# A change to a kernel

A Trainium2 kernel in raw Bass. Each change is traced through the code before it is run; then its result is given, and at the end why.

## The inputs

From the reference program:

~~~python
D_MODEL = 1024
BATCH = 1
SEQ = 128
DEPTH = 2
DEC_BATCH = 1
DEC_SEQ = 256
PAST_LEN = 128
GRID_W = 64
CHUNK = 128
Q_BLOCK = 128
EPS = 1e-6
H_SSD = 8
P_SSD = 64
D_SSD = H_SSD * P_SSD
G_SSD = 2
N_SSD = 64
CONV_W = 5
CONV_DIM = D_SSD + 2 * G_SSD * N_SSD
SSD_PROJ = D_SSD + CONV_DIM + 2 * H_SSD
H_RET = 4
DK_RET = 64
DV_RET = 64
D_RET = H_RET * DV_RET
RET_PROJ = 2 * H_RET * DK_RET + 2 * H_RET * DV_RET
H_MLA = 4
Q_RANK = 256
KV_RANK = 128
NOPE_DIM = 64
ROPE_DIM = 32
V_DIM = 64
D_MLA = H_MLA * V_DIM
MLA_PROJ = Q_RANK + KV_RANK + ROPE_DIM
ROPE_BASE = 10000.0
D_MIX = D_SSD + D_RET + D_MLA
D_IN = SSD_PROJ + RET_PROJ + MLA_PROJ
D_FF = -(-8 * D_MODEL // (3 * 256)) * 256
kernel_name = 'hybrid_ssd_retention_mla_diffusion_step'
~~~

The reference program's inputs, by name, type and shape:

~~~text
x_prompt: float32 [1, 128, 1024]
x_sample: float32 [1, 256, 1024]
c: float32 [1, 1024]
state_ssd: float32 [1, 2, 2, 8, 64, 64]
state_ret: float32 [1, 2, 2, 4, 64, 64]
cache_mla_ckv: float32 [1, 2, 128, 128]
cache_mla_krope: float32 [1, 2, 128, 32]
c_ctx: float32 [1024]
w_ada: float32 [2, 1024, 6144]
b_ada: float32 [2, 6144]
norm1_w: float32 [2, 1024]
w_in: float32 [2, 1024, 2736]
ssd_conv_w: float32 [2, 5, 768]
ssd_conv_b: float32 [2, 768]
ssd_dt_bias: float32 [2, 2, 8]
ssd_A_log: float32 [2, 2, 8]
ssd_D: float32 [2, 8]
ssd_norm_w: float32 [2, 512]
ret_decay_logit: float32 [2, 2, 4]
ret_gn_w: float32 [2, 256]
mla_q_norm_w: float32 [2, 256]
mla_w_uq: float32 [2, 256, 384]
mla_kv_norm_w: float32 [2, 128]
mla_w_ukv: float32 [2, 128, 512]
w_out: float32 [2, 1024, 1024]
norm2_w: float32 [2, 1024]
ffn_w1: float32 [2, 1024, 5632]
ffn_w2: float32 [2, 2816, 1024]
final_norm_w: float32 [1024]
~~~

## The kernel

This version passes the check below. Parts that the changes do not touch are left out, as marked.

~~~python
from contextlib import ExitStack
import numpy as np
import concourse.bass as bass
from concourse import mybir
F32 = mybir.dt.float32
F32R = mybir.dt.float32r
BF16 = mybir.dt.bfloat16
ALU = mybir.AluOpType
ACT = mybir.ActivationFunctionType
AX_X = mybir.AxisListType.X
P = 128
D = 1024
KD = D // P
DEPTH = 2
CTX, LAT = 128, 256
T = CTX + LAT
# ... lines 17 to 20 left out
RANKQ, RANKKV, ROPE, NOPE = 256, 128, 32, 64
DFF = 2816
KF = DFF // P
# ... lines 24 to 26 left out
PADT = T + 8
CONVT = T + 4
CS = (0, 132, 260)
LATC = CS[1]
BLK = KD * 2 * P
N_WIN, N_WOUT, N_F1, N_F2 = 11, 4, KF, 2 * KD
CKV_BLOCK, SIDE = 7, ROPE + 16
# ... lines 34 to 36 left out
TB = T + 2
FFN = N_WIN + N_WOUT
DOWN = FFN + N_F1
PART_TILES = 8
# ... lines 41 to 54 left out
(K_ID, K_ONE, K_EPS, K_BADA, K_FN, K_COND, K_N1, K_SUM, EARLY) = columns(P, P, 1, DEPTH * 48, KD, 2 * KD, DEPTH * KD, 2)
(K_U, K_L, K_SU, K_SL, K_BD, K_PF, K_PB, K_IP, K_IB, K_COS, K_SIN, K_PERM, K_PC, K_SEL, CONSTW) = \
    [EARLY + w for w in columns(*[P] * 9, LAT, LAT, NOPE + ROPE, 2, HS)]
U_RQ, U_RK, U_RV, U_MQ, U_CKV, U_KR, U_Z, U_G = 0, 2, 4, 6, 8, 9, 10, 14
KR0 = NOPE
CUMR = (0, 64, 96)
# ... lines 61 to 66 left out
def program(nc, x_d, const_d, small_d, win_d, wdt_d, wout_d, wf1_d, wf2_d, wada0_d, wada_d, y_d, sssd_d, sret_d, ckv_d, kr_d):
    with ExitStack() as ctx:
        def sb(name, shape, dt=F32, stack=ctx):
            return stack.enter_context(nc.sbuf_tensor(name, shape, dt))
        def sem(name):
            return ctx.enter_context(nc.semaphore(name))
# ... lines 73 to 81 left out
        x_in0 = sem("x_in0")
# ... lines 83 to 87 left out
        w_used = sem("w_used")
        dt_hi = sem("dt_hi")
        dt_split = sem("dt_split")
        kr_in = sem("kr_in")
        dt_used = sem("dt_used")
# ... lines 93 to 99 stand in the diff
        ada_used = sem("ada_used")
        ada_out = sem("ada_out")
        ada_tr = sem("ada_tr")
# ... lines 103 to 121 left out
        gsq_ready = sem("gsq_ready")
        ms_ready = sem("ms_ready")
        ln_ready = sem("ln_ready")
# ... lines 125 to 130 stand in the diff
        u_ready = sem("u_ready")
        up_raw = sem("up_raw")
        pads_zeroed = sem("pads_zeroed")
        conv_ready = sem("conv_ready")
        v_ready = sem("v_ready")
        dt_taken = sem("dt_taken")
# ... lines 137 to 206 left out
        dve_step = sem("dve_step")
# ... lines 208 to 212 left out
        h_hi, h_lo = sb("h_hi", [P, KD, TB], F32R), sb("h_lo", [P, KD, TB], F32R)
        shifted = sb("shifted", [P, 2, 2, 2])
# ... lines 215 to 223 left out
        modl = sb("modl", [P, 48, 2])
        sel = sb("sel", [P, HS], BF16)
        nv, ny, nt = (sb(n, [P, 2, T]) for n in ("nv", "ny", "nt"))
        with ExitStack() as place:
            mix_b = sb("mix_b", [P, KW2 + 2, T], F32R, place)
        upad = sb("upad", [P, 6, PADT])
        dt_stage = nt[:, 1, 0:KD * SIDE]
        ps = ctx.enter_context(nc.psum_tensor("ps", [P, 8, 512], F32))
# ... lines 232 to 234 left out
        with ExitStack() as region:
            sq = sb("sq", [P, KD, T], F32, region)
# ... lines 237 to 300 left out
        def cc(k, n=P):
            return const[:, k:k + n]
# ... lines 303 to 306 left out
        def over(ap, n):
            return ap.unsqueeze(1).to_broadcast([ap.shape[0], n, ap.shape[1]])
        ident, ones = cc(K_ID), cc(K_ONE)
        tri = (cc(K_U), cc(K_L))
        after = (cc(K_SL), cc(K_SU))
        eps = cc(K_EPS, 1)
        STATE_JOBS = ((0, 0), (0, 1), (1, 0), (2, 1))
        def slot(L, n):
# ... lines 315 to 320 stand in the diff
        block = ctx.enter_context(nc.Block())
        @block.sync
        def _(sp):
# ... lines 324 to 328 left out
            def load_w(L, n, src, width=BLK, i=0, per=0):
                j = slot(L, n)
                sp.wait_ge(w_split, i * per + (L * NB + n + 1))
                sp.dma_start(stage[:, j, 0:width], src).then_inc(stage_in[j], 16)
# ... lines 333 to 339 left out
            for L in range(DEPTH):
# ... lines 341 to 366 left out
                sp.wait_ge(kr_in, L + 1)
                sp.dma_start(ckv_d[L], ck[:, 0:CTX]).then_inc(stored, 16)
                sp.dma_start(kr_d[L], u[KR0:KR0 + ROPE, U_KR, 0:CTX]).then_inc(stored, 16)
# ... lines 370 to 381 left out
                for t in range(3 - 2 * L):
                    load_up(t + L * 2 + N_F1 // 2 - 4)
                    sp.wait_ge(rstd_ready, L * RSTD + 6)
# ... lines 385 to 390 left out
            for k in range(0, KD, 2):
                sp.wait_ge(y_ready, k + 2)
                sp.dma_start(y_d[:, k:k + 2, :], sq[:, k:k + 2, :]).then_inc(stored, 16)
            sp.wait_ge(stored, 16 * (4 * DEPTH + KD // 2))
        @block.tensor
        def _(pe):
            mm, tp = nc.tensor.matmul, nc.tensor.transpose
# ... lines 398 to 408 left out
            def wide_block(L, n, b, i=0, width=TB, beside=None, tiles=2):
                w_ready(L, n, i, 2)
                for s in range(tiles):
                    for k in range(KD):
                        last = split_mm(ps[:, b + s, 0:width], wtile(slot(L, n), tiles * k + s), hk(k, width), k, KD)
                        if beside and (s, k) == (1, 1):
                            beside()
                last.then_inc(w_used, 1)
# ... lines 417 to 429 left out
            def sum_squares(summed, total, squared, newest):
# ... lines 431 to 433 left out
                mm(ps[:, 7, 0:T], ones, newest, start=False, stop=True).then_inc(ms_ready, 1)
            pe.sem_inc(w_used, 2)
            pe.sem_inc(ada_used, 4)
            pe.sem_inc(ada_tr, 1)
            def dt_tile(L, k, width):
                pe.wait_ge(h_ready, L * 16 + k + 1)
                cols = slice(k * SIDE, (k + 1) * SIDE)
                last = split_mm(ps[0:SIDE, 6, 0:width], (dthi[:, cols], dtlo[:, cols]), hk(k, width), k, KD)
                if k == KD - 1:
                    last.then_inc(dt_used, 1)
            def win_tile(L, n, k, width):
                for s in range(2):
                    last = split_mm(ps[:, bank(n) + s, 0:width], wtile(slot(L, n), 2 * k + s), hk(k, width), k, KD)
                if k == KD - 1:
# ... lines 448 to 455 stand in the diff
            pe.wait_ge(zeroed, 2)
            idle_products(8)
            pe.wait_ge(const_in, 16)
            for k in range(KD // 2):
                pe.wait_ge(sq0_pairs, k + 1)
                last = mm(ps[:, 7, 0:T], ones, sq[:, k, :], start=(k == 0), stop=(k == KD // 2 - 1))
            last.then_inc(ms_ready, 1)
            pe.wait_ge(cond_ready, 1)
            def ada0_chunk(m):
# ... lines 465 to 468 left out
                for k in range(KD):
                    j = k % 4
                    last = mm(ps[j * CW:(j + 1) * CW, 4, half], cond[:, k, :], ada0[m][:, k, :], start=(k < 4), stop=(k >= 4))
                    if k == 3:
                        last.then_inc(ada_used, 1)
# ... lines 474 to 483 stand in the diff
            def turn_dt(L):
                pe.wait_ge(dt_taken, L + 1)
                for c in range(NCH):
                    last = tp(ps[:, 5, c * 16:c * 16 + 16], nt[ROPE:SIDE, 0, c * P:c * P + P],
                              const[ROPE:SIDE, K_ID + ROPE:K_ID + SIDE])
                last.then_inc(dt_tr, 1)
            for m in range(2):
                ada0_chunk(m)
                idle_products(1)
                ada0_sum(m)
                idle_products(1)
# ... lines 495 to 517 stand in the diff
                    w_ready(L, 0)
                    for k in range(KD):
                        dt_tile(L, k, TB)
                        win_tile(L, 0, k, TB)
                        if k == 4:
                            sum_squares(L * 12, ny[:, 1, :], L * 16, nv[:, 1, :])
# ... lines 524 to 531 left out
                pe.wait_ge(kr_in, L + 1)
# ... lines 533 to 550 left out
                def turn_values(c, bank):
                    for t in range(4):
                        last = tp(ps[:, bank, t * P:t * P + P], v[:, t, CS[c]:CS[c] + P], ident)
                    last.then_inc(tr_ps, 1)
# ... lines 555 to 561 stand in the diff
                pe.wait_ge(v_ready, L * 6 + 6)
                for c in range(NCH):
                    last = tp(ps[:, 5, P + c * P:P + c * P + P], v[:, 4, CS[c]:CS[c] + P], ident)
                last.then_inc(tr_ps, 1)
                pe.wait_ge(tr_ready, L * 4 + 3)
                ada_turn(L * TURNS + 1, bank=7)
                pe.wait_ge(tr_ready, L * 4 + 4)
                for s, (c, d) in enumerate(STATE_JOBS):
                    pe.wait_ge(vte_ready, L * 4 + s + 1)
                    for g in range(2):
                        last = mm(ps[d * 64:d * 64 + 64, 6 - s // 2 * 2, g * 256:g * 256 + 256],
                                  bt[:, c, g * 64:g * 64 + 64], vte[s][:, g * 256:g * 256 + 256], start=True, stop=True)
# ... lines 574 to 580 stand in the diff
                        last = mm(ps[:, 3, t0:t1], ones, part_sq, start=True, stop=True)
                    last.then_inc(ms_ready, 1)
                pe.wait_ge(cumt_ready, L * 2 + 2)
                pe.wait_ge(sel_ready, 1)
                pe.wait_ge(mod_ready, L * TURNS + 3)
                for c in range(NCH):
                    for g in range(2):
# ... lines 588 to 606 left out
                        if q == 5:
# ... lines 608 to 610 left out
                            pe.wait_ge(u_ready, L * N_WIN + 6)
# ... lines 612 to 683 left out
                pe.wait_ge(u_ready, L * N_WIN + N_WIN)
# ... lines 685 to 712 left out
                for hp in range(2):
                    c0 = C_UKV + hp * 128
                    mm(ps[:, 2 + hp, 0:512], small[:, c0:c0 + 128], ck[:, 0:512], start=True, stop=True).then_inc(k_ps, 1)
# ... lines 716 to 721 left out
                pe.wait_ge(rstd_ready, L * RSTD + 4)
# ... lines 723 to 739 left out
                def wout_tile(half, m, b):
# ... lines 741 to 745 left out
                    last.then_inc(w_used if m % 4 == 3 else wo_ps, 1)
                def wout_part(m, k0, k1):
# ... lines 748 to 750 left out
                    if k1 == KW2:
                        last.then_inc(w_used if m % 4 == 3 else wo_ps, 1)
# ... lines 753 to 815 left out
                for k in range(KD):
                    pe.wait_ge(h_ready, L * 16 + KD + k + 1)
# ... lines 818 to 821 left out
                last.then_inc(w_used, 1)
# ... lines 823 to 841 left out
                def ffn_down(i, m, first=False):
                    pe.wait_ge(x_ready, L * 24 + i * 2 + (2 * KD + m))
                    for j in range(2):
# ... lines 845 to 850 left out
                        last.then_inc(w_used, 1)
# ... lines 852 to 859 left out
        def _(act):
            f = nc.scalar.activation
            def split_hi(L, n, width=BLK, i=0, per=0):
                g = L * NB + n
                act.wait_ge(w_used, i * per + (g + 1))
                act.wait_ge(stage_in[g % 2], i * (8 * per) + 16 * (g // 2 + 1))
                f(whi[:, g % 2, 0:width], stage[:, g % 2, 0:width], ACT.Copy).then_inc(w_hi, 1)
            def split_dt(L):
                act.wait_ge(dt_in, L * 16 + 16)
                act.wait_ge(dt_used, L)
                f(dthi[:], dt_stage, ACT.Copy).then_inc(dt_hi, 1)
            def rstd(val, src, width, inv):
                act.wait_ge(ms_ready, val)
                act.wait_ge(rstd_ready, val)
                y = ny[:, 0:width, :]
                f(y, src, ACT.Ln, bias=eps, scale=inv).then_inc(ln_ready, 1)
                act.wait_ge(ln_ready, val)
                f(y, y, ACT.Exp, scale=-0.5).then_inc(y0_ready, 1)
            def square(k):
                f(sq[:, k, :], x[:, k, :], ACT.Square).then_inc(sq_ready, 1)
            def shifts_high(b):
                f(h_hi[:, :, T:TB], modl[:, b:b + KD, :], ACT.Copy).then_inc(shift_hi, 1)
            def scaled_high(k, a):
                for st, t0, t1 in streams:
                    last = f(h_hi[:, k, t0:t1], x[:, k, t0:t1], ACT.Copy, scale=modl[:, a + k, st:st + 1])
                last.then_inc(h_hi_ready, 1)
            def ffn_tile(L, i, j, width):
# ... lines 887 to 893 left out
                f(hid_hi[:, bass.ds(i * 2 + j, 1), :], (ny, nt)[j][:, 1:2, :], ACT.Copy).then_inc(hid_hi_ready, 1)
            def mix_high(L, k, src):
                if k < 6:
                    act.wait_ge(mix_src, L * 6 + k + 1)
                f(mix_t[k][0], src, ACT.Copy).then_inc(mix_hi, 1)
            def use_exp_and_ln():
                nc.scalar.preload_act_table_set("natural_log_exp_and_others")
            act.dma_start(x[:, 0:KD // 2, :], x_d[:, 0:KD // 2, :]).then_inc(x_in0, 16)
# ... lines 902 to 909 left out
            f(cond[:, :, 0:2], cc(K_COND, 2 * KD).rearrange("p (k s) -> p k s", s=2), ACT.Silu).then_inc(cond_ready, 1)
            act.wait_ge(x_in1, 16)
            for k in range(KD // 2, KD):
                f(sq[:, k, :], x[:, k, :], ACT.Square).then_inc(sq0_ready, 1)
            use_exp_and_ln()
# ... lines 915 to 923 stand in the diff
                if L:
                    rstd(L * RSTD + 1, ps[:, 7:8, 0:T], 1, 1.0 / D)
                def silu_channels(t):
                    act.wait_ge(conv_ready, L * 6 + t + 1)
                    f(v[:, t, :], v[:, t, :], ACT.Silu, bias=sc(C_CB + t)).then_inc(v_ready, 1)
                def split_next(n):
# ... lines 930 to 955 stand in the diff
                                o = (2, LATC + 2 - CTX)[st]
                                dst = upad[:, 2 * n + a, t0 + o:t1 + o]
                            else:
# ... lines 959 to 988 stand in the diff
                f(cum[:].rearrange("p d c h -> p (d c h)"), ps[:, 5, 0:48], ACT.Copy).then_inc(cum_ready, 1)
                f(tedt[:].rearrange("p d c h -> p (d c h)"), ps[:, 5, 48:96], ACT.Exp).then_inc(cum_ready, 1)
                f(cd[:], ps[:, 5, 96:96 + HS], ACT.Exp).then_inc(cum_ready, 1)
                act.wait_ge(cumt_ps, L + 1)
                f(cumt[:], cum_rows, ACT.Copy).then_inc(cumt_hi, 1)
                win_out(2)
                split_next(2)
# ... lines 996 to 1010 stand in the diff
                f(xt[:, 2, :], ps[:, 0, :], ACT.Copy).then_inc(tr_ready, 1)
                act.wait_ge(tr_ps, L * 4 + 4)
                f(bt[:].rearrange("p c n -> p (c n)"), ps[:, 5, P:P + T], ACT.Copy).then_inc(tr_ready, 1)
                use_exp_and_ln()
                act.wait_ge(v_ready, L * 6 + 6)
                for g in range(2):
                    rows = slice(g * 64, g * 64 + 64)
                    for half in range(2):
                        f(cstack[half * 64:half * 64 + 64, g, :], v[rows, 5, CS[1]:CS[1] + LAT], ACT.Copy).then_inc(cc_ready, 1)
                for c in range(NCH):
                    for g in range(2):
# ... lines 1022 to 1033 left out
                        if q == 3:
                            act.wait_ge(u_ready, L * N_WIN + 8)
# ... lines 1036 to 1038 left out
                            for part_sq, t0, t1 in lat_sq:
                                f(part_sq, u[:, U_CKV, t0:t1], ACT.Square).then_inc(gsq_ready, 1)
                        if q == 4:
                            act.wait_ge(ms_ready, L * RSTD + 2)
                            act.wait_ge(rstd_ready, L * RSTD + 2)
# ... lines 1044 to 1047 left out
                        if q == 5:
                            for cr in range(NCH - 1):
                                act.wait_ge(kv_ps, L * 3 + cr + 1)
                                f(kvt[:, cr, :], ps[:, 5 + cr, :], ACT.Copy).then_inc(kv_ready, 1)
# ... lines 1052 to 1054 left out
                            f(kvt[:, NCH - 1, :], ps[:, 5 + NCH - 1, :], ACT.Copy).then_inc(kv_ready, 1)
# ... lines 1056 to 1068 left out
                act.wait_ge(u_ready, L * N_WIN + N_WIN - 1)
                f(u[:, U_Z:U_Z + 4, :], u[:, U_Z:U_Z + 4, :], ACT.Silu).then_inc(gates_ready, 1)
                def take_query(h):
                    act.wait_ge(q_ps, L * HM + h + 1)
                    f(qh[0:96, h, :], ps[0:96, h % 2, 0:T], ACT.Copy).then_inc(q_taken, 1)
                take_query(0)
                take_query(1)
                act.wait_ge(u_ready, L * N_WIN + N_WIN)
# ... lines 1077 to 1079 left out
                f(ck[:, P:2 * P], sc(C_CKV, P), ACT.Copy).then_inc(ck_ready, 1)
                act.wait_ge(kr_in, L + 1)
                f(kr[rrow, 0:CTX], u[rrow, U_KR, 0:CTX], ACT.Copy).then_inc(kr_ready, 1)
                f(kr[rrow, CTX:2 * P], small[rrow, C_KR:C_KR + P], ACT.Copy).then_inc(kr_ready, 1)
                act.wait_ge(ssd_gated, L * 2 + 2)
                act.wait_ge(w_used, L * NB + N_WIN + 2)
# ... lines 1086 to 1092 left out
                for h in range(HM):
                    act.wait_ge(k_ps, L * 2 + h // 2 + 1)
                    f(kh[0:64, h, :], ps[h % 2 * 64:h % 2 * 64 + 64, 2 + h // 2, 0:512], ACT.Copy).then_inc(k_ready, 1)
                for kt in range(4):
                    act.wait_ge(vm_ps, L * 4 + kt + 1)
                    f(vm[:, kt, :], ps[:, 2 if kt % 2 else 7, 0:256], ACT.Copy).then_inc(vm_ready, 1)
                act.wait_ge(centred, L + 1)
                f(ry2[:], ry[:], ACT.Square).then_inc(gsq_ready, 1)
                act.wait_ge(w_used, L * NB + N_WIN + 2)
# ... lines 1102 to 1104 left out
                for i in range(NATT + 2):
# ... lines 1106 to 1112 left out
                    if i >= 2:
# ... lines 1114 to 1118 left out
                        f(pt[:, a % 4 // 2, a % 2, 0:nk * P], ps[:, 2 + a % 2, 0:nk * P], ACT.Copy).then_inc(pt_ready, 1)
# ... lines 1120 to 1146 left out
                def down_square(t):
# ... lines 1148 to 1152 left out
                    f(nv[:, t % 2, :], x[:, t, :], ACT.Square).then_inc(sq_ready, 1)
                use_exp_and_ln()
                if L + 1 < DEPTH:
                    act.wait_ge(fact1, 2)
                    act.wait_ge(w_used, L * NB + DOWN + 2)
# ... lines 1158 to 1169 left out
        def _(dve):
            steps = [0]
            tt, ts, stt = nc.vector.tensor_tensor, nc.vector.tensor_scalar, nc.vector.scalar_tensor_tensor
            def step(ins):
                steps[0] += 1
                ins.then_inc(dve_step, 1)
                dve.wait_ge(dve_step, steps[0])
            def split_lo(L, n, width=BLK, i=0, per=0):
                g = L * NB + n
                dve.wait_ge(w_hi, i * per + (g + 1))
                tt(wlo[:, g % 2, 0:width], stage[:, g % 2, 0:width], whi[:, g % 2, 0:width].bitcast(F32), ALU.subtract)\
                    .then_inc(w_split, 1)
            def split_dt(L):
                dve.wait_ge(dt_hi, L + 1)
                tt(dtlo[:], dt_stage, dthi[:].bitcast(F32), ALU.subtract).then_inc(dt_split, 1)
# ... lines 1185 to 1187 left out
            def ada_mod(turn, p, w=1, bank=4):
                dve.wait_ge(ada_tr, turn + 1)
                for half in range(w):
                    for st in range(2):
                        t0 = (p + half) * PART_TILES
# ... lines 1193 to 1197 left out
            def rstd(val, src, width, inv):
                n, y, t = nv[:, 0:width, :], ny[:, 0:width, :], nt[:, 0:width, :]
                dve.wait_ge(ln_ready, val)
                ts(n, src, -0.5 * inv, -0.5 * EPS, ALU.mult, ALU.add)
                dve.wait_ge(y0_ready, val)
                step(tt(t, y, y, ALU.mult))
                step(tt(t, t, n, ALU.mult))
                stt(n, t, 1.5, y, ALU.add, ALU.mult).then_inc(rstd_ready, 1)
                dve.wait_ge(rstd_ready, val + 1)
            def shifts_low(b, n):
                dve.wait_ge(shift_hi, n)
                tt(h_lo[:, :, T:TB], modl[:, b:b + KD, :], h_hi[:, :, T:TB].bitcast(F32), ALU.subtract)
            def scaled_low(n, k, a):
                dve.wait_ge(h_hi_ready, n)
                for st, t0, t1 in streams:
                    last = stt(h_lo[:, k, t0:t1], x[:, k, t0:t1], modl[:, a + k, st:st + 1], h_hi[:, k, t0:t1].bitcast(F32),
                               ALU.mult, ALU.subtract)
                last.then_inc(h_ready, 1)
            def shifted_from(p, b, tiles=2):
                nc.vector.tensor_copy(shifted[:, p, 0:tiles], ps[:, b:b + tiles, T:TB])
            def mix_low(L, k, src):
                dve.wait_ge(mix_hi, L * KD + k + 1)
                tt(mix_t[k][1], src, mix_t[k][0].bitcast(F32), ALU.subtract).then_inc(mix_ready, 1)
# ... lines 1221 to 1226 left out
            def wout_residual(L, half, m, bank):
                if m % 4 == 3:
                    dve.wait_ge(w_used, L * NB + N_WIN + 2 * half + m // 4 + 3)
# ... lines 1230 to 1232 left out
            def mixer_gates(L):
                dve.wait_ge(mod_ready, L * TURNS + 3)
                nc.vector.tensor_copy(modl[:, 16:24, :], mod[:, base(L, 16), :]).then_inc(gate1_ready, 1)
# ... lines 1236 to 1239 left out
            nc.vector.memset(upad[:], 0.0).then_inc(zeroed, 1)
# ... lines 1241 to 1244 left out
            dve.sem_inc(rstd_ready, 1)
            dve.sem_inc(w_split, 2)
            dve.sem_inc(up_raw, 2)
            dve.wait_ge(x_in0, 16)
            for k in range(KD // 2):
                last = tt(sq[:, k, :], x[:, k, :], x[:, k, :], ALU.mult)
            step(last)
            for k in range(KD // 2):
                dve.wait_ge(sq0_ready, k + 1)
                tt(sq[:, k, :], sq[:, k, :], sq[:, k + KD // 2, :], ALU.add).then_inc(sq0_pairs, 1)
            def ada0_taken(m):
# ... lines 1256 to 1290 stand in the diff
            nc.vector.tensor_copy(sel[:], cc(K_SEL, HS)).then_inc(sel_ready, 1)
            for L in range(DEPTH):
                if L:
                    split_lo(L, 1)
                    rstd(L * RSTD + 1, ps[:, 7:8, 0:T], 1, 1.0 / D)
                def evac(n):
                    dve.wait_ge(w_used, L * NB + n + 3)
                    if n >= 2:
                        dve.wait_ge(u_ready, L * N_WIN + n - 1)
                    b = bank(n)
                    shifted_from(n % 2, b, 1 if n == CKV_BLOCK else 2)
                    if n < 3:
                        tt(upad[:, 2 * n:2 * n + 2, 2:2 + CTX], ps[:, b:b + 2, 0:CTX], over(nv[:, 0, 0:CTX], 2), ALU.mult)
                        last = tt(upad[:, 2 * n:2 * n + 2, LATC + 2:LATC + 2 + LAT], ps[:, b:b + 2, CTX:T],
                                  over(nv[:, 0, CTX:T], 2), ALU.mult)
                    elif n == CKV_BLOCK:
                        last = tt(u[:, U_CKV, :], ps[:, b, 0:T], nv[:, 0, :], ALU.mult)
                    else:
                        last = tt(u[:, 2 * n - 6:2 * n - 4, :], ps[:, b:b + 2, 0:T], over(nv[:, 0, :], 2), ALU.mult)
                    last.then_inc(u_raw, 1)
                def conv_pair(t):
                    dve.wait_ge(tap_ready, L * 6 + t + 2)
                    for w in range(1, CONVW):
                        for a in (t, t + 1):
                            ins = stt(v[:, a, :], upad[:, a, w:w + CONVT], sc(C_CW + w * 6 + a), v[:, a, :], ALU.mult, ALU.add)
                            if w == CONVW - 1:
                                ins.then_inc(conv_ready, 1)
                            elif a == t + 1:
                                step(ins)
                def dt_biased():
                    dve.wait_ge(dt_tr, L + 1)
                    dve.wait_ge(small_in, L * 16 + 16)
                    ts(spx[:, 48:60], sc(C_LGB, 12), -1.0, None, ALU.mult)
                    step(tt(spx[:, 0:48].rearrange("p (c n) -> p c n", c=NCH),
                            ps[:, 5, 0:48].rearrange("p (c n) -> p c n", c=NCH), over(sc(C_DTB, 16), NCH), ALU.add))
                    stt(spp[:], spx[:], -1.0, spx[:], ALU.mult, ALU.max).then_inc(abs_ready, 1)
                def step_sizes():
                    dve.wait_ge(exps_ready, L * 2 + 2)
                    step(ts(spq[:], sps[:], 2.0, None, ALU.add))
                    step(nc.vector.reciprocal(spq[:], spq[:]))
                    step(tt(sps[:], sps[:], spq[:], ALU.mult))
                    step(tt(spq[:], sps[:], sps[:], ALU.mult))
                    step(ts(spp[:], spq[:], 1.0 / 15, None, ALU.mult))
                    for odd in (13, 11, 9, 7, 5, 3):
                        step(stt(spp[:], spp[:], 1.0 / odd, spq[:], ALU.add, ALU.mult))
                    ts(spx[:], spx[:], 0.0, None, ALU.max)
                    step(stt(spp[:], spp[:], 1.0, sps[:], ALU.add, ALU.mult))
                    step(stt(dts[:], spp[:], 2.0, spx[:], ALU.mult, ALU.add))
                    nc.vector.memset(loga_wide[:, 48:80], 0.0)
                    stt(loga.rearrange("p c d h -> p c (d h)"), dts[:, 0:48].rearrange("p (c n) -> p c n", c=NCH), -1.0,
# ... lines 1341 to 1372 stand in the diff
                dve.wait_ge(cumt_rest, L + 1)
                low = slice(CUMR[1], P)
                nc.vector.tensor_copy(cumt[low, :], rest[low]).then_inc(cumt_ready, 1)
                dve.wait_ge(cumt_ready, L * 2 + 1)
                low = slice(CUMR[2], P)
# ... lines 1378 to 1385 stand in the diff
                       ALU.mult).then_inc(tedt_ready, 1)
                split_lo(L, 5)
                ada_rows(L * 6 + 2)
                h8 = "p (h n) -> p h n"
                dve.wait_ge(h0_copied, L + 1)
                for d, half in enumerate(halves):
                    tt(enter[1 - d][half].rearrange(h8, h=HS), small[half, C_H0S:C_H0S + 512].rearrange(h8, h=HS),
                       cd[half].unsqueeze(2).to_broadcast([64, HS, 64]), ALU.mult).then_inc(hs_decayed, 1)
# ... lines 1394 to 1398 left out
                for d, half in enumerate(halves):
                    tt(enter[1 - d][half], enter[1 - d][half], ps[half, 4, :], ALU.add).then_inc(ssd_state, 1)
# ... lines 1401 to 1406 left out
                for c in range(NCH):
                    for g in range(2):
                        q = 2 * c + g
                        dve.wait_ge(score_ps, L * 6 + q + 1)
                        if q >= 2:
                            dve.wait_ge(amat_ready, L * 6 + q - 1)
                        for d in range(2):
# ... lines 1414 to 1421 stand in the diff
                        if c:
                            dve.wait_ge(ec_ready, L * 8 + 2 * (q - 1))
                        for hh in range(HSG):
                            h = g * HSG + hh
                            last = ts(ew[:, q % 2, hh, :], ps[:, 5, hh * P:hh * P + P], cum[:, 0, c, h:h + 1], None, ALU.subtract)
                        step(last)
# ... lines 1428 to 1444 left out
                        if q == 5:
# ... lines 1446 to 1451 left out
                            stt(ny[:], nt[:], 1.5, ny[:], ALU.add, ALU.mult).then_inc(rstd_ready, 1)
                            dve.wait_ge(rstd_ready, L * RSTD + 3)
                            for m in range(2):
                                uq = u[:, U_MQ + m, :]
                                stt(uq, uq, sc(C_QN + m), ny[:, 0, :], ALU.mult, ALU.mult).then_inc(qn_ready, 1)
                        if q == 1:
                            dve.wait_ge(rexp_ready, L + 1)
                            for d in range(2):
                                for o in range(2):
                                    last = stt(rmt[d][:, o], rmt[d][:, o], 0.125, over(tri[d], 2), ALU.mult, ALU.mult)
                            step(last)
                            tt(rm, rmt[0], rmt[1], ALU.add).then_inc(rmat_ready, 1)
                            ts(ter[:], ter[:], 0.125, None, ALU.mult).then_inc(rmat_ready, 1)
                            fwd, bwd = halves
                            nc.vector.tensor_copy(late_r[bwd, :], enter_r[0][bwd])
                            step(tt(late_r[fwd, :].rearrange(h8, h=HR), enter_r[0][fwd].rearrange(h8, h=HR),
# ... lines 1468 to 1475 stand in the diff
                    dve.wait_ge(rst_ps, L * 4 + s + 1)
                    half = halves[d]
                    if s < 2:
                        last = nc.vector.tensor_copy(rout[half, :], ps[half, 5 + s % 2, 0:256])
                    else:
                        last = tt(enter_r[1 - d][half], enter_r[1 - d][half], ps[half, 5 + s % 2, 0:256], ALU.add)
# ... lines 1482 to 1495 left out
                for c0, t0, t1 in ((0, 0, CTX), (LATC, CTX, T)):
                    z = u[:, U_Z:U_Z + 4, t0:t1]
                    tt(z, z, v[:, 0:4, c0:c0 + t1 - t0], ALU.mult).then_inc(ssd_gated, 1)
# ... lines 1499 to 1506 left out
                dve.wait_ge(kr_in, L + 1)
                step(tt(kr[rrow, 256:512], u[rrow, U_KR, CTX:T], cos, ALU.mult))
                tt(kr[rrow, 256:512], kr[rrow, 256:512], rt[rrow, 0, :], ALU.add).then_inc(kr_ready, 1)
# ... lines 1510 to 1516 left out
                for hp in range(2):
# ... lines 1518 to 1524 left out
                    tt(q, q, rt[rrow], ALU.add).then_inc(q_ready, 1)
                dve.wait_ge(ry_ps, L * 3 + 3)
                nc.vector.tensor_copy(ry[:], ps[:, 0:2, 0:T]).then_inc(ry_taken, 1)
                for m in range(4):
                    z = u[:, U_Z + m, :]
                    stt(z, z, sc(C_SN + m), nv[:, 0, :], ALU.mult, ALU.mult).then_inc(mix_src, 1)
                dve.wait_ge(mu_ps, L + 1)
                dve.wait_ge(ry_taken, L + 1)
                tt(ry[:], ry[:], ps[:, 0:2, 0:T], ALU.subtract).then_inc(centred, 1)
# ... lines 1534 to 1538 left out
                for i in range(NATT + 1):
                    if i in (5, 6):
                        m = i - 5
                        dve.wait_ge(rstd_ready, L * RSTD + 5)
# ... lines 1543 to 1547 left out
                    if i < NATT:
# ... lines 1549 to 1551 left out
                        ts(att[:, 1, i:i + 1], att[:, 0, i:i + 1], -SCALE, None, ALU.mult).then_inc(max_ready, 1)
                    if i >= 1:
# ... lines 1554 to 1558 left out
                        ts(w, w, att[:, 3, a:a + 1], None, ALU.mult).then_inc(p_ready, 1)
                    if i == 1:
                        ada_mod(L * TURNS + 2, L * 6 + 3, 2)
                        dve.wait_ge(ln_ready, L * RSTD + 4)
                        ts(nv[:], ps[:, 5:7, 0:T], -0.5, -0.5 * EPS, ALU.mult, ALU.add).then_inc(halved, 1)
                    if i == 2:
                        dve.wait_ge(y0_ready, L * RSTD + 4)
                        tt(nt[:], ny[:], ny[:], ALU.mult).then_inc(root_step, 1)
                    if i == 3:
                        dve.wait_ge(root_step, L * 2 + 1)
                        dve.wait_ge(halved, L * 2 + 2)
                        tt(nt[:], nt[:], nv[:], ALU.mult).then_inc(root_step, 1)
                    if i == 4:
                        dve.wait_ge(root_step, L * 2 + 2)
                        stt(nv[:], nt[:], 1.5, ny[:], ALU.add, ALU.mult).then_inc(rstd_ready, 1)
# ... lines 1574 to 1580 left out
                split_lo(L, N_WIN + 3)
                dve.wait_ge(mod_ready, L * TURNS + 4)
                nc.vector.tensor_copy(modl[:, 24:32, :], mod[:, base(L, 24), :]).then_inc(fact2, 1)
                stt(modl[:, 32:40, :], mod[:, base(L, 32), :], 1.0, spread(sc(C_N2, KD), 2, [P, KD]), ALU.add,
                    ALU.mult).then_inc(fact2, 1)
# ... lines 1586 to 1592 stand in the diff
                        split_lo(L, FFN)
                scaled_low(L * 16 + 2 * KD, KD - 1, 32)
                split_lo(L, FFN + 1)
                rstd(L * RSTD + 5, ps[:, 7:8, 0:T], 1, 1.0 / D)
                def ffn_tile(i, j, width):
                    t = (ny, nt)[j]
                    dve.wait_ge(w_used, L * NB + i * 2 + (FFN + j + 3))
                    shifted_from(j, 2 * j)
                    tt(t[:], ps[:, 2 * j:2 * j + 2, 0:T], over(nv[:, 0, :], 2), ALU.mult).then_inc(up_raw, 1)
# ... lines 1602 to 1620 left out
                nc.vector.tensor_copy(modl[:, 40:48, :], mod[:, base(L, 40), :]).then_inc(gate2_ready, 1)
                dve.wait_ge(gate2_ready, L + 1)
                if L + 1 < DEPTH:
                    dve.wait_ge(mod_ready, (L + 1) * TURNS + 2)
                    nc.vector.tensor_copy(modl[:, 0:8, :], mod[:, base(L + 1, 0), :]).then_inc(fact1, 1)
                    stt(modl[:, 8:16, :], mod[:, base(L + 1, 8), :], 1.0, spread(cc(K_N1 + (L + 1) * KD, KD), 2, [P, KD]),
                        ALU.add, ALU.mult).then_inc(fact1, 1)
                for j in range(2):
                    ffn_tile(N_F1 // 2 - 1, j, F2BLK)
                for t in range(KD):
                    for j in range(2):
                        if t < KD - 1:
                            split_lo(L, DOWN + 2 * t + j + 2, F2BLK)
                    if t == KD - 1 and L + 1 < DEPTH:
                        split_dt(L + 1)
                        split_lo(L + 1, 0)
                    dve.wait_ge(w_used, L * NB + DOWN + 2 * t + 1 + 3)
                    residual(L, t % 2, t, 40)
# ... lines 1639 to 1645 stand in the diff
                stt(sq[:, k, :], x[:, k, :], cc(K_FN + k, 1), nv[:, 0, :], ALU.mult, ALU.mult).then_inc(y_ready, 1)
        @block.gpsimd
        def _(pool):
            g = nc.gpsimd
            dtv = dts[:, 0:48].rearrange("p (c d h) -> p c d h", c=NCH, d=2)
            for L in range(DEPTH):
# ... lines 1652 to 1660 left out
                pool.wait_ge(kr_in, L + 1)
                back = nt[:].rearrange("p a t -> p (a t)")[:, 0:HSG * P].rearrange("p (h i) -> p h i", h=HSG)
                for c in range(NCH):
                    for gr in range(2):
# ... lines 1665 to 1675 left out
                        g.tensor_tensor(amat[:, q % 2], amat[:, q % 2], back, ALU.add).then_inc(amat_ready, 1)
# ... lines 1677 to 1694 left out
                for k in range(1, KD - 1):
# ... lines 1696 to 1698 left out
                    g.tensor_tensor(sq[:, 0, :], sq[:, 0, :], sq[:, k, :], ALU.add).then_inc(sq_summed, 1)
                if L + 1 < DEPTH:
                    pool.wait_ge(w_used, L * NB + FFN + 2)
                    g.memset(upad[:], 0.0).then_inc(pads_zeroed, 1)
# ... lines 1703 to 1747 left out
def kernel(x_prompt, x_sample, c, state_ssd, state_ret, cache_mla_ckv, cache_mla_krope, c_ctx, w_ada, b_ada, norm1_w,
# ... lines 1749 to 1755 left out
    def tiles(a):
# ... lines 1757 to 1794 left out
        arr(mla_w_ukv).reshape(n, P, HM, 2, 64).transpose(0, 1, 3, 2, 4).reshape(n, P, 512)], axis=2)
# ... lines 1796 to 1817 left out
~~~

## The check

Each version is built for the chip and then run in the instruction-level simulator with its race detector on. The run must end, and the outputs must be finite and agree with the reference within bounds. A version can fail by a data race, a semaphore race, a deadlock, NaN or inf, wrong values, a read of memory that it has not written, or a refusal by the build. The simulator fills memory that was never written with NaN and refuses most reads of bytes that still belong to an earlier tile. The race detector takes semaphore waits and drains, with what follows from them, as order. Queue order serves between TensorE's matmuls and transposes, except in the row-tile case below; on another engine it does not order a compute instruction's write after an earlier compute instruction's read, whatever the distance. It also counts as data races, when nothing orders them, two engines on one PSUM bank and 32-partition quadrant, reads included; two matmuls from different row tiles of one tiling mode into one bank and quadrant; and two Pool instructions in which different Q7 cores both read or both write the same 16 partitions, the cores being counted from each operand's start partition. A wait on an engine's compute instruction covers its earlier compute instructions. Most reads of SBUF or PSUM bytes last written under another tensor's name are refused, padding included.

## Change 1, to the kernel above

~~~diff
--- before.py
+++ after.py
@@ -93,7 +93,6 @@
         ada0_rows = sem("ada0_rows")
         ada0_tr = sem("ada0_tr")
         mod0_ready = sem("mod0_ready")
-        hn_ready = sem("hn_ready")
         sq0_ready = sem("sq0_ready")
         tap_ready = sem("tap_ready")
         sq0_pairs = sem("sq0_pairs")
@@ -125,6 +124,7 @@
         y0_ready = sem("y0_ready")
         rstd_ready = sem("rstd_ready")
         shift_hi = sem("shift_hi")
+        fact0 = sem("fact0")
         h_hi_ready = sem("h_hi_ready")
         h_ready = sem("h_ready")
         u_raw = sem("u_raw")
@@ -315,6 +315,8 @@
             return (L * NB + n) % 2
         def win_width(n):
             return KD * P if n == CKV_BLOCK else BLK
+        def sum_bank(m):
+            return 5 if m % 2 == 0 else 1 if m < 4 else 7
         def bank(n):
             return 2 * ((n + 1) % 2)
         streams = ((0, 0, CTX), (1, CTX, T))
@@ -448,8 +450,8 @@
                     last.then_inc(w_used, 1)
             def win_block(L, n, beside=None):
                 if n >= 2:
-                    pe.wait_ge(u_raw if L else u_ready, n - 1)
-                wide_block(L, n, bank(n), width=TB if L else T, beside=beside, tiles=1 if n == CKV_BLOCK else 2)
+                    pe.wait_ge(u_raw, L * N_WIN + n - 1)
+                wide_block(L, n, bank(n), beside=beside, tiles=1 if n == CKV_BLOCK else 2)
             def idle_products(n):
                 for _ in range(n):
                     mm(ps[:, 2, 0:T], upad[:, 0, 0:P], upad[:, 1, 0:T], start=True, stop=True)
@@ -474,10 +476,10 @@
                 last.then_inc(ada_used, 1)
             def ada0_sum(m):
                 pe.wait_ge(ada0_rows, m + 1)
-                if m == 1:
+                if m == 5:
                     pe.wait_ge(rstd_ready, 2)
                 for p in range(2):
-                    last = mm(ps[:, 5 + m % 2 * 2, 4 * m + 2 * p:4 * m + 2 * p + 2],
+                    last = mm(ps[:, sum_bank(m), 4 * m + 2 * p:4 * m + 2 * p + 2],
                               adac[:, m % 2 * 256 + p * P:m % 2 * 256 + p * P + P],
                               const[:, K_SUM:K_SUM + 2], start=True, stop=True)
                 last.then_inc(ada0_tr, 1)
@@ -495,23 +497,21 @@
             for m in range(KD):
                 if m + 2 < KD:
                     ada0_chunk(m + 2)
-                if m == 0:
-                    idle_products(2)
                 if m >= 5:
                     if m == 5:
                         w_ready(0, 1)
-                    win_tile(0, 1, m - 5, T)
-                if m + 2 < KD:
-                    ada0_sum(m + 2)
+                    win_tile(0, 1, m - 5, TB)
                 if m == 0:
                     pe.wait_ge(dt_split, 1)
                     w_ready(0, 0)
-                dt_tile(0, m, T)
-                win_tile(0, 0, m, T)
-            win_tile(0, 1, 3, T)
+                dt_tile(0, m, TB)
+                win_tile(0, 0, m, TB)
+                if m + 2 < KD:
+                    ada0_sum(m + 2)
+            win_tile(0, 1, 3, TB)
             turn_dt(0)
             for k in range(4, KD):
-                win_tile(0, 1, k, T)
+                win_tile(0, 1, k, TB)
             for L in range(DEPTH):
                 if L:
                     pe.wait_ge(dt_split, L + 1)
@@ -555,7 +555,7 @@
                 turn_values(0, 6)
                 turn_values(1, 7)
                 win_block(L, 4)
-                pe.wait_ge(u_raw if L else u_ready, 4)
+                pe.wait_ge(u_raw, L * N_WIN + 4)
                 turn_values(2, 0)
                 for k in range(4, KD):
                     ada_block(L * 6 + 2, k)
@@ -574,7 +574,7 @@
                     last.then_inc(st_ps, 1)
                 def query_sums():
                     pe.wait_ge(gsq_ready, L * 4 + 2)
-                    pe.wait_ge(u_raw if L else u_ready, 9)
+                    pe.wait_ge(u_raw, L * N_WIN + 9)
                     for m in range(2):
                         mm(ps[:, 2, 0:T], ones, q_sq[m], start=(m == 0), stop=(m == 1))
                     for part_sq, t0, t1 in lat_sq:
@@ -915,9 +915,11 @@
             split_hi(0, 0)
             rstd(1, ps[:, 7:8, 0:T], 1, 1.0 / D)
             split_dt(0)
+            act.wait_ge(x_in0, 16)
             for m in range(KD):
-                act.wait_ge(hn_ready, m + 1)
-                f(h_hi[:, m, 0:T], sq[:, m, :], ACT.Copy).then_inc(h_hi_ready, 1)
+                act.wait_ge(fact0, m + 1)
+                f(h_hi[:, m, T:TB], modl[:, m, :], ACT.Copy).then_inc(shift_hi, 1)
+                scaled_high(m, 8)
                 if m == 2:
                     split_hi(0, 1)
             for L in range(DEPTH):
@@ -930,26 +932,10 @@
                     if n < N_WIN - 1:
                         split_hi(L, n + 2, win_width(n + 2))
                 def take_rotary_keys():
-                    if L:
-                        act.wait_ge(dt_taken, L + 1)
-                        src = nt[0:ROPE, 0, :]
-                    else:
-                        act.wait_ge(dt_used, 1)
-                        src = ps[0:ROPE, 6, 0:T]
-                    f(u[KR0:KR0 + ROPE, U_KR, :], src, ACT.Copy).then_inc(kr_in, 1)
-                def copy_out(n):
-                    act.wait_ge(w_used, n + 3)
-                    b = bank(n)
-                    if n < 3:
-                        f(upad[:, 2 * n:2 * n + 2, 2:2 + CTX], ps[:, b:b + 2, 0:CTX], ACT.Copy)
-                        last = f(upad[:, 2 * n:2 * n + 2, LATC + 2:LATC + 2 + LAT], ps[:, b:b + 2, CTX:T], ACT.Copy)
-                    elif n == CKV_BLOCK:
-                        last = f(u[:, U_CKV, :], ps[:, b, 0:T], ACT.Copy)
-                    else:
-                        last = f(u[:, 2 * n - 6:2 * n - 4, :], ps[:, b:b + 2, 0:T], ACT.Copy)
-                    last.then_inc(u_ready, 1)
-                def add_shift(n):
-                    act.wait_ge(u_raw, n + 1)
+                    act.wait_ge(dt_taken, L + 1)
+                    f(u[KR0:KR0 + ROPE, U_KR, :], nt[0:ROPE, 0, :], ACT.Copy).then_inc(kr_in, 1)
+                def win_out(n):
+                    act.wait_ge(u_raw, L * N_WIN + n + 1)
                     for a in range(1 if n == CKV_BLOCK else 2):
                         for st, t0, t1 in streams:
                             if n < 3:
@@ -959,30 +945,19 @@
                                 dst = u[:, 2 * n - 6 + a, t0:t1]
                             last = f(dst, dst, ACT.Identity, bias=shifted[:, n % 2, a, st:st + 1])
                     last.then_inc(u_ready, 1)
-                def win_out(n):
-                    (add_shift if L else copy_out)(n)
                 def first_taps(t):
                     act.wait_ge(u_ready, L * N_WIN + t // 2 + 1)
                     for a in (t, t + 1):
                         f(v[:, a, :], upad[:, a, 0:CONVT], ACT.Copy, scale=sc(C_CW + a)).then_inc(tap_ready, 1)
-                if L == 0:
-                    take_rotary_keys()
                 act.wait_ge(small_in, L * 16 + 16)
-                if L == 0:
-                    win_out(0)
-                    split_next(0)
-                else:
-                    split_next(0)
-                    win_out(0)
-                    first_taps(0)
-                    split_next(1)
-                    take_rotary_keys()
+                split_next(0)
+                win_out(0)
+                first_taps(0)
+                split_next(1)
+                take_rotary_keys()
                 f(expa[:], sc(C_ALOG, 16), ACT.Exp).then_inc(exps_ready, 1)
                 act.wait_ge(abs_ready, L + 1)
                 f(sps[:], spp[:], ACT.Exp, scale=-1.0).then_inc(exps_ready, 1)
-                if L == 0:
-                    first_taps(0)
-                    split_next(1)
                 win_out(1)
                 first_taps(2)
                 act.wait_ge(cum_ps, L + 1)
@@ -996,15 +971,11 @@
                 for t in range(4):
                     silu_channels(t)
                 first_taps(4)
-                if L == 0:
-                    win_out(3)
-                    split_next(3)
                 for c in range(2):
                     act.wait_ge(tr_ps, L * 4 + c + 1)
                     f(xt[:, c, :], ps[:, 6 + c, :], ACT.Copy).then_inc(tr_ready, 1)
-                if L:
-                    win_out(3)
-                    split_next(3)
+                win_out(3)
+                split_next(3)
                 for t in range(4, 6):
                     silu_channels(t)
                 act.wait_ge(tr_ps, L * 4 + 3)
@@ -1256,35 +1227,29 @@
                 half = slice(m % 2 * 256, m % 2 * 256 + 256)
                 dve.wait_ge(ada_used, 4 + 2 * m + 2)
                 nc.vector.tensor_copy(adac[:, half], ps[:, 4, half]).then_inc(ada0_rows, 1)
-            def normed(m):
-                tt(sq[:, m, :], x[:, m, :], nv[:, 0, :], ALU.mult)
             def modulated(m):
                 dve.wait_ge(ada0_tr, m + 1)
-                step(tt(modl[:, bass.ds(m, 2, step=8), :],
-                        ps[:, 5 + m % 2 * 2, 4 * m:4 * m + 4].rearrange("p (a s) -> p a s", a=2),
+                step(tt(modl[:, bass.ds(m, 2, step=8), :], ps[:, sum_bank(m), 4 * m:4 * m + 4].rearrange("p (a s) -> p a s", a=2),
                         const[:, bass.ds(K_BADA + m, 2, step=8)].unsqueeze(2).to_broadcast([P, 2, 2]), ALU.add))
-                step(stt(modl[:, 8 + m, :], modl[:, 8 + m, :], 1.0, cc(K_N1 + m, 1).to_broadcast([P, 2]), ALU.add, ALU.mult))
-                for st, t0, t1 in streams:
-                    last = ts(sq[:, m, t0:t1], sq[:, m, t0:t1], modl[:, 8 + m, st:st + 1], modl[:, m, st:st + 1],
-                              ALU.mult, ALU.add)
-                last.then_inc(hn_ready, 1)
-            def normed_low(m):
-                dve.wait_ge(h_hi_ready, m + 1)
-                tt(h_lo[:, m, 0:T], sq[:, m, :], h_hi[:, m, 0:T].bitcast(F32), ALU.subtract).then_inc(h_ready, 1)
+                stt(modl[:, 8 + m, :], modl[:, 8 + m, :], 1.0, cc(K_N1 + m, 1).to_broadcast([P, 2]), ALU.add, ALU.mult)\
+                    .then_inc(fact0, 1)
+                dve.wait_ge(fact0, m + 1)
+            def block_low(m):
+                dve.wait_ge(shift_hi, m + 1)
+                tt(h_lo[:, m, T:TB], modl[:, m, :], h_hi[:, m, T:TB].bitcast(F32), ALU.subtract)
+                scaled_low(m + 1, m, 8)
+            ada0_taken(0)
             split_lo(0, 0)
-            ada0_taken(0)
-            rstd(1, ps[:, 7:8, 0:T], 1, 1.0 / D)
             ada0_taken(1)
-            normed(0)
             for m in range(KD):
                 modulated(m)
                 if m == 0:
                     split_dt(0)
+                block_low(m)
+                if m == 1:
+                    rstd(1, ps[:, 7:8, 0:T], 1, 1.0 / D)
                 if m == 3:
                     split_lo(0, 1)
-                if m < KD - 1:
-                    normed(m + 1)
-                normed_low(m)
                 if m + 2 < KD:
                     ada0_taken(m + 2)
             dve.wait_ge(rest_in, 16)
@@ -1341,32 +1306,24 @@
                         over(expa[:], NCH), ALU.mult, ALU.mult).then_inc(loga_ready, 1)
                     ts(lg[:], dts[:, 48:60], -1.0, None, ALU.mult).then_inc(loga_ready, 1)
                 dve.wait_ge(dt_used, L + 1)
-                if L == 0:
-                    nc.vector.tensor_copy(nt[ROPE:SIDE, 0, :], ps[ROPE:SIDE, 6, 0:T]).then_inc(dt_taken, 1)
-                    dt_biased()
-                    split_lo(L, 2)
-                    step_sizes()
-                    split_lo(L, 3)
-                    conv_pair(0)
-                else:
-                    side = slice(0, SIDE)
-                    nc.vector.tensor_copy(shifted[side, 1, 0, :], ps[side, 6, T:TB])
-                    step(tt(nt[side, 0, :], ps[side, 6, 0:T], nv[side, 0, :], ALU.mult))
-                    for st, t0, t1 in streams:
-                        last = ts(nt[side, 0, t0:t1], nt[side, 0, t0:t1], shifted[side, 1, 0, st:st + 1], None, ALU.add)
-                    last.then_inc(dt_taken, 1)
+                side = slice(0, SIDE)
+                nc.vector.tensor_copy(shifted[side, 1, 0, :], ps[side, 6, T:TB])
+                step(tt(nt[side, 0, :], ps[side, 6, 0:T], nv[side, 0, :], ALU.mult))
+                for st, t0, t1 in streams:
+                    last = ts(nt[side, 0, t0:t1], nt[side, 0, t0:t1], shifted[side, 1, 0, st:st + 1], None, ALU.add)
+                last.then_inc(dt_taken, 1)
+                if L:
                     dve.wait_ge(pads_zeroed, L)
-                    evac(0)
-                    split_lo(L, 2)
-                    conv_pair(0)
-                    dve.wait_ge(dt_taken, L + 1)
-                    evac(1)
-                    dt_biased()
-                    split_lo(L, 3)
-                    step_sizes()
+                evac(0)
+                split_lo(L, 2)
+                conv_pair(0)
+                dve.wait_ge(dt_taken, L + 1)
+                evac(1)
+                dt_biased()
+                split_lo(L, 3)
+                step_sizes()
                 conv_pair(2)
-                if L:
-                    evac(2)
+                evac(2)
                 dve.wait_ge(cumt_hi, L + 1)
                 rest = ny[:].rearrange("p a t -> p (a t)")
                 tt(rest, cum_rows, cumt[:], ALU.subtract).then_inc(cumt_rest, 1)
@@ -1378,8 +1335,7 @@
                 tt(cumt[low, :], rest[low], cumt[low, :], ALU.subtract).then_inc(cumt_ready, 1)
                 split_lo(L, 4)
                 conv_pair(4)
-                if L:
-                    evac(3)
+                evac(3)
                 dve.wait_ge(cum_ready, L * 3 + 3)
                 for d in range(2):
                     tt(tedt[:, d], tedt[:, d], dts[:, 0:48].rearrange("p (c d h) -> p d c h", c=NCH, d=2)[:, d],
@@ -1414,8 +1370,7 @@
                             tt(stm[:, d, g, :], ps[:, 7, 0:P], tri[d], ALU.mult).then_inc(stm_ready, 1)
                         if c and g == 0:
                             skip(c - 1)
-                        if L:
-                            evac(4 + q)
+                        evac(4 + q)
                         dve.wait_ge(row_ps, L * 6 + q + 1)
                         if q >= 2:
                             dve.wait_ge(y_ps, L * 6 + q - 1)
@@ -1468,8 +1423,7 @@
                                        cdr[fwd].unsqueeze(2).to_broadcast([64, HR, 64]), ALU.mult))
                             step(tt(enter_r[0][bwd].rearrange(h8, h=HR), enter_r[0][bwd].rearrange(h8, h=HR),
                                        cdr[bwd].unsqueeze(2).to_broadcast([64, HR, 64]), ALU.mult))
-                if L:
-                    evac(10)
+                evac(10)
                 skip(NCH - 1)
                 def ret_end(s):
                     c, d = STATE_JOBS[s]
@@ -1586,7 +1540,7 @@
                 for m in range(KD):
                     wout_residual(L, 1, m, SECOND[m % 4])
                     if m == 0:
-                        shifts_low(24, 2 * L + 1)
+                        shifts_low(24, KD + 2 * L + 1)
                     else:
                         scaled_low(L * 16 + KD + m, m - 1, 32)
                     if m == 5:
@@ -1639,7 +1593,7 @@
                     if L + 1 < DEPTH:
                         if t == 0:
                             dve.wait_ge(fact1, 2)
-                            shifts_low(0, 2 * L + 2)
+                            shifts_low(0, KD + 2 * L + 2)
                         scaled_low((L + 1) * 16 + t + 1, t, 8)
             rstd(RSTD * DEPTH + 1, ps[:, 7:8, 0:T], 1, 1.0 / D)
             for k in range(KD):
~~~

### Trace

1. Hunks in diff order.
 - `hn_ready` goes and `fact0` comes: the semaphore count is unchanged.
 - `sum_bank(m)`: bank 5 for even m, bank 1 for m = 1, 3, bank 7 for m = 5, 7.
 - `win_block` always runs at width TB and waits `u_raw, L * N_WIN + n - 1`.
 - `ada0_sum` uses `sum_bank`; its `rstd_ready` wait moves from m = 1 to m = 5.
 - Tensor prelude: TB widths, `ada0_sum(m + 2)` after the tiles, `idle_products(2)` gone.
 - Two more `u_raw` waits are rebased, to +4 and +9.
 - ACT prelude: waits `x_in0` and `fact0`, writes h_hi columns T:TB (`shift_hi`), then `scaled_high(m, 8)`.
 - ACT layer body: `copy_out` goes, `add_shift` becomes `win_out`, and both layers share one order.
 - Vector prelude: `normed` and `normed_low` go, `block_low` comes, `rstd` moves to m = 1.
 - Vector layer body: the dt and `evac` path runs for both layers.
 - `shifts_low` thresholds gain KD.

2. Algebra. Layer 0 formerly normalized x before the product. It now feeds x times the factor, plus two shift columns; `evac` multiplies by nv and `win_out` adds `shifted`. With W(x·a)·rstd + W·shift the result is the same, as rstd varies only by token.

3. Prelude factors. Is modl complete when ACT reads it? `modulated(m)` writes modl[:, m] and the raw modl[:, 8 + m] under `step`, then the stt ends with `.then_inc(fact0, 1)`. So `act.wait_ge(fact0, m + 1)` covers both columns. The vector engine waits `fact0` too before `scaled_low` uses the factor as a scalar; the Trainium skill's vector page says that its drain does not make a same-engine read after write safe. Values: m = 0 gives 1, m = 4 gives 5, m = 7 gives 8.

4. x reads. ACT now reads x[:, 0:4]; it waits `x_in0, 16` just before the loop, and `x_in1` stands earlier. The vector engine waited `x_in0`, and it waited `sq0_ready`, which follows ACT's `x_in1` wait. Both halves are covered.

5. Columns T:TB. Are they written before a TB-wide matmul? ACT writes h_hi[:, m, T:TB] and increments `shift_hi`; `block_low` waits m + 1 and writes h_lo[:, m, T:TB]; `scaled_low(m + 1, m, 8)` waits `h_hi_ready` and increments `h_ready`. `dt_tile` waits `h_ready, L * 16 + k + 1`, so all four pieces precede the read. Width 386 fits the 512-column bank. Closed.

6. Bank 7. `ps[:, 7, 0:T]` holds the sum of squares, read by ACT's Ln and then by the vector ts, which waits `ln_ready`. Could a sum overwrite it early? Sums 0 to 4 now use banks 5, 1, 5, 1, 5. Sum 5 waits `rstd_ready, 2`: one seeded plus one from `rstd(1)`. Sum 7 follows on the same engine.

7. Bank reuse between sums. The skill's PSUM page says engines on one bank and quadrant collide even at other columns, so sum m + 2 against `modulated(m)` matters.
 - Sum 3 writes bank 1 and waits `ada0_rows` 4, which is `ada0_taken(3)`, issued at the end of vector trip 1 after the stepped read of `modulated(1)`.
 - Sum 4 against `modulated(2)` in bank 5: rows 5 comes from trip 2's end.
 - Sum 7 against `modulated(5)` in bank 7: rows 8 comes from trip 5's end.
 None overlap.

8. Bank 1 against block 1. `bank(1)` is 0, so `win_tile(0, 1, ...)` writes banks 0 and 1 from m = 5. The last vector reader of sums in bank 1 is `modulated(3)`. The tensor engine's trip 4 waited `h_ready` 5, which follows that read. `turn_dt(0)` writes bank 5 after `h_ready` 8, so after `modulated(6)`. Both hold.

9. Prelude cycle? Tensor trip m: chunk m + 2, tiles m, sum m + 2. Tiles m need `h_ready` m + 1, so `modulated(m)`, so sum m, issued in trip m - 2 or before the loop.
 - m = 0: sums 0 and 1 need `ada0_taken(0)` and `ada0_taken(1)`, both before the vector loop; the `split_lo(0, 0)` between them needs only ACT's `split_hi(0, 0)`. `dt_split` comes from vector trip 0 before `block_low(0)`.
 - m = 3: sum 5 needs rstd, finished in vector trip 1; ACT did its Ln and Exp before its loop.
 - m = 5: block 1 needs `split_lo(0, 1)` from vector trip 3, and ACT made its high half at m = 2.
 - m = 7: no sum remains.
 Chunk m + 3 still follows sum m + 2, so its bank 4 write stays behind the rows wait. No cycle here.

10. adac and nt. `ada0_taken(m + 2)` overwrites the half sum m reads, after `modulated(m)` waited `ada0_tr`. rstd of width 1 uses nt[:, 0], while `dt_stage` is nt[:, 1], all 8·48 = 384 columns. They are disjoint.

11. Layer 0, dt. `dve.wait_ge(dt_used, 1)`, then the copy of bank 6 columns T:TB to `shifted[side, 1, 0, :]`, a stepped tt, and the two ts with `dt_taken`. The step's wait covers the copy before it is read as a scalar. `evac(1)` overwrites shifted[:, 1] only after `dve.wait_ge(dt_taken, L + 1)`. nv is complete because rstd ends by waiting its own `rstd_ready`.

12. Layer 0 order across engines. `evac(0)` waits `w_used` 3 (2 seeded plus block 0). ACT: `split_next(0)`, `win_out(0)` at `u_raw` 1, `first_taps(0)`; vector `conv_pair(0)` then sees `tap_ready` 2. `evac(1)` needs `w_used` 4; the tensor engine passes `turn_dt(0)` on `dt_taken` 1, which precedes `evac(0)`. ACT's `split_next(1)` also needs `w_used` 4. `dt_biased` gets `dt_tr`; `split_lo(L, 3)` gets ACT's high half; `step_sizes` gets `exps_ready` 2 after ACT's `abs_ready`. No ring forms.

13. upad. Does the idle product still read it when `evac(0)` writes? The idle products precede block 0 on the tensor engine, and `w_used` 3 covers them. The start memset zeroes the pads and is long covered by vector waits; `pads_zeroed` is waited only for L = 1.

14. `u_raw` count. `evac` runs for n = 0 to 3, 4 + q with q = 0 to 5, and 10: eleven, equal to N_WIN. Layer 1 starts at 11. `win_block(0, 2)` waits 1, which frees bank 2 after `evac(0)`; `win_block(1, 2)` waits 12. The +4 wait precedes `turn_values(2, 0)`, after `evac(3)` left bank 0. `evac(n)` waits `u_ready` n - 1 before reusing `shifted`. The counts agree.

15. `shift_hi`. Layer 0 adds 8. Then `KD + 2 * L + 1` gives 9, `KD + 2 * L + 2` gives 10, and layer 1 gives 11. `h_ready` and `h_hi_ready` keep eight each for the prelude.

16. New hazard: T:TB is now read by layer 0's win blocks and rewritten for the feed-forward. ACT waits `w_used, L * NB + N_WIN + 2`, which is 13 and covers all eleven blocks, before the second-half work; the vector engine passed `evac(10)`. modl[:, 0:16] is rewritten by `fact1`'s producers, far behind the `h_hi_ready` waits. The lines calling `shifts_high` are left out, but the printed wait stands in ACT's stream at both places ahead of the attention loop.

17. Weighing. Every rebased threshold matches its increments, and layer 0 takes the sequence formerly printed under `if L`. The riskiest new access is the reuse of bank 1 for sums 1 and 3 under block 1, closed by `pe.wait_ge(h_ready, L * 16 + k + 1)` in trip 4. Left-out lines carry some residual risk. The forecast is that the version passes.

Verdict before the run: it passes the check (chance of passing: 88 in 100).

### Result

The version passed the check. It also gave the right result on a Trainium2 chip.

## Why change 1 passed

A near version failed with a data race:

~~~text
PsumBankConflict: PSUM bank conflict (core 0): PE WRITE(ps) and the earlier DVE READ(ps) both use PSUM bank 5, partitions 0-31, and nothing orders them: the earlier instruction is DVE instruction #14 and engine PE is only synchronized with DVE instructions through #13.
Prior Instruction I-6275 : DVE TensorTensor wait:S[ada0_tr]>=1 out=[dt.float32@modl_set:[[96, 128], [16, 2], [1, 2]]] in=[dt.float32@ps_set+2560:[[4096, 128], [1, 4]], dt.float32@const_set+257:[[2165, 128], [8, 2], [0, 2]]] op=AluOpType.add  update:S[dve_step]++1
[cut]
~~~

From that version to this one (the hunks that bear on the fault; 4 others are left out):

~~~diff
--- before.py
+++ after.py
@@ -317,4 +316,6 @@
         def win_width(n):
             return KD * P if n == CKV_BLOCK else BLK
+        def sum_bank(m):
+            return 5 if m % 2 == 0 else 1 if m < 4 else 7
         def bank(n):
             return 2 * ((n + 1) % 2)
@@ -476,6 +477,8 @@
             def ada0_sum(m):
                 pe.wait_ge(ada0_rows, m + 1)
+                if m == 5:
+                    pe.wait_ge(rstd_ready, 2)
                 for p in range(2):
-                    last = mm(ps[:, 5, 4 * m + 2 * p:4 * m + 2 * p + 2],
+                    last = mm(ps[:, sum_bank(m), 4 * m + 2 * p:4 * m + 2 * p + 2],
                               adac[:, m % 2 * 256 + p * P:m % 2 * 256 + p * P + P],
                               const[:, K_SUM:K_SUM + 2], start=True, stop=True)
@@ -1226,10 +1230,10 @@
             def modulated(m):
                 dve.wait_ge(ada0_tr, m + 1)
-                step(tt(modl[:, bass.ds(m, 2, step=8), :], ps[:, 5, 4 * m:4 * m + 4].rearrange("p (a s) -> p a s", a=2),
+                step(tt(modl[:, bass.ds(m, 2, step=8), :], ps[:, sum_bank(m), 4 * m:4 * m + 4].rearrange("p (a s) -> p a s", a=2),
                         const[:, bass.ds(K_BADA + m, 2, step=8)].unsqueeze(2).to_broadcast([P, 2, 2]), ALU.add))
                 stt(modl[:, 8 + m, :], modl[:, 8 + m, :], 1.0, cc(K_N1 + m, 1).to_broadcast([P, 2]), ALU.add, ALU.mult)\
                     .then_inc(fact0, 1)
                 dve.wait_ge(fact0, m + 1)
-            def low(m):
+            def block_low(m):
                 dve.wait_ge(shift_hi, m + 1)
                 tt(h_lo[:, m, T:TB], modl[:, m, :], h_hi[:, m, T:TB].bitcast(F32), ALU.subtract)
~~~

The weak place is the pair of column sums issued before the tensor loop. `ada0_sum(1)` waits only `ada0_rows` 2, which `ada0_taken(1)` supplies ahead of `modulated(0)`. So nothing orders sum 1's write after the vector read of sum 0. Only separate banks make that legal: `return 5 if m % 2 == 0 else 1 if m < 4 else 7` puts sum 0 in bank 5 and sum 1 in bank 1. The original kernel had the same protection in `5 + m % 2 * 2`.

The near version wrote and read every sum in bank 5. Its message names the read: `wait:S[ada0_tr]>=1`, four columns at `ps_set+2560`, that is 5 · 512, so `modulated(0)`. The tensor engine was synchronized through instruction #13 only, one short; #13 is likely `ada0_taken(1)`. The write is not named and is likely sum 1. Different columns do not help: the Trainium skill's PSUM page says two engines may not use one bank and quadrant together, and the check counts this as a race.

Sums two apart may share a bank, because `ada0_taken(m + 2)` follows `modulated(m)` and sum m + 2 waits for it. Odd sums use bank 1 before block 1 starts at trip 5, and bank 7 only after `pe.wait_ge(rstd_ready, 2)`.

The trace in hindsight. The forecast was right. Steps 6 to 8 decided it: step 6 sets out the alternating banks 5, 1, 5, 1, 5, and step 7 applies the bank rule to sums two apart. Neither says outright that adjacent sums have no order and rely on the alternation alone, which is what the near run exposed; step 17 ranked bank 1 under block 1 as riskier.

Recounted: `rstd_ready` 2, eleven `evac` calls, `shift_hi` 9, 10 and 11, `w_used` 13.

Step 16 rested partly on left-out calls to `shifts_high`; the pass settles that doubt for the simulator.

To carry over. When column sums handed from the tensor engine to the vector engine are moved to other PSUM banks, check each next write against the reader of the previous sum: either a wait covers that read or the two must use different banks or quadrants, since disjoint columns do not suffice.
